# A change to a kernel

A Trainium2 kernel in raw Bass. Each change is traced through the code before it is run; then its result is given, and at the end why.

## The inputs

From the reference program:

~~~python
D_MODEL = 1024
BATCH = 1
SEQ = 256
DEPTH = 1
CTX_LEN = 256
GRID_W = 64
EPS = 1e-6
HG_HEADS = 4
HG_DK = 128
HG_DV = 128
HG_KDIM = HG_HEADS * HG_DK
HG_WIDTH = HG_HEADS * HG_DV
CHUNK = 32
HY_WIDTH = 512
HY_SHORT = 3
HY_EMB = 33
HY_FILTER_HIDDEN = 64
HY_FILTER_SCALE = 0.05
HY_DECAY_TARGET = 1e-2
HY_FAST_PCT = 0.3
HY_SLOW_PCT = 1.5
SPLIT_POINTS = (HG_KDIM, 2 * HG_KDIM, 3 * HG_KDIM, 3 * HG_KDIM + HG_WIDTH,
                3 * HG_KDIM + 2 * HG_WIDTH, 3 * HG_KDIM + 2 * HG_WIDTH + 3 * HY_WIDTH)
IN_WIDTH = 3 * HG_KDIM + 2 * HG_WIDTH + 3 * HY_WIDTH + 2 * D_MODEL
N_GROUPS = 4
EXPERTS_PER_GROUP = 8
TOP_K = 2
D_EXPERT = 512
F32 = jnp.float32
DEPTH_2 = 2
N_RET_HEADS = 4
RET_HEAD_DIM = 128
N_GLA_HEADS = 4
GLA_KEY_DIM = 64
GLA_VAL_DIM = 128
GLA_GATE_RANK = 16
GLA_GATE_NORM = 16.0
D_FF = 4 * D_MODEL
CHUNK_2 = 64
ROPE_BASE = 10000.0
LN2 = 0.6931471805599453
RET_W = N_RET_HEADS * RET_HEAD_DIM
GLA_K = N_GLA_HEADS * GLA_KEY_DIM
MIX_W = RET_W + GLA_V
def setup_inputs(seed=0):
    out = dict(first_inputs(seed))
    for name, value in second_inputs(seed + 1).items():
        if name != "x":
            out[name + "_2"] = value
    return out
def setup_inputs(seed=0):
    import zlib
    import numpy as np
    out = dict(_drawn_inputs(seed))
    spreads = {}
    factors = {'ctx': 8.0,
     'c_ctx': 8.0,
     'ada_b': 3.046,
     'norm1_g': 3.208,
     'hgrn_lb': 4.907,
     'hgrn_norm_g': 6.71,
     'hy_conv_b': 8.0,
     'hy_filt_b1': 3.816,
     'hy_filt_freq1': 5.273,
     'hy_filt_freq2': 6.138,
     'moe_router_g_b': 28.287,
     'moe_router_e_b': 24.729,
     'norm1_g_2': 4.085,
     'gla_gate_b_2': 3.722,
     'gla_norm_g_2': 8.0,
     'norm2_g_2': 4.344,
     'final_g_2': 2.712,
     'norm2_g': 2.979}
    for name, (base, spread) in spreads.items():
        noise = np.random.default_rng([zlib.crc32(name.encode()), seed]).standard_normal(out[name].shape)
        drawn = base * np.exp(spread * noise) if base else spread * noise
        out[name] = jnp.asarray(drawn.astype(out[name].dtype))
    for name, factor in factors.items():
        out[name] = (out[name] * factor).astype(out[name].dtype)
    return out
~~~

## The kernel

This version passes the check below. Parts that the changes do not touch are left out, as marked.

~~~python
from contextlib import ExitStack
import numpy as np
import concourse.bass as bass
from concourse import mybir
F32 = mybir.dt.float32
F32R = mybir.dt.float32r
BF16 = mybir.dt.bfloat16
I32 = mybir.dt.int32
ALU = mybir.AluOpType
ACT = mybir.ActivationFunctionType
AX = mybir.AxisListType
P = 128
# ... lines 13 to 49 left out
def tables():
# ... lines 51 to 63 left out
    ident = np.eye(P, dtype=f)
# ... lines 65 to 69 left out
    t["base"] = np.ascontiguousarray(np.concatenate([ident, ones, r32f, r32b, fold], axis=1))
# ... lines 71 to 118 left out
def build(nc, T, out):
    ctx = ExitStack()
    with ctx:
# ... lines 122 to 124 left out
        def S(name):
            if name not in sems:
                sems[name] = ctx.enter_context(nc.semaphore(name))
            return sems[name]
        base = sb("base", [P, 2 * P + 2 * L + 16])
# ... lines 130 to 152 left out
        ps = [ctx.enter_context(nc.psum_tensor(f"bank{b}", [P, 512], F32))[:, :] for b in range(8)]
        ident, ones = base[:, 0:P], base[:, P:2 * P]
        fold = base[:, 2 * P + 2 * L:2 * P + 2 * L + 16]
        r32 = [base[:, 2 * P:2 * P + L], base[:, 2 * P + L:2 * P + 2 * L]]
# ... lines 157 to 388 left out
        ROWT = [b2t[:, 2688:2944], b2t[:, 2944:3200]]
        COLT = b2t[:, 3200:3204]
        gmask = A(18564, 256).bitcast(I32).rearrange("p (a b) -> p a b", a=2)
        lgam = A(18820, 24)
        ROT = A3(23968, 4, L)
        def halves(flat):
            return flat.rearrange("p (a b) -> p a b", a=2)
        first_w, second_w = [A3(22944, 2, L), A3(23456, 2, L)], [halves(mrow[0]), halves(RS[:, :])]
        third_w = [[A3(18848, 2, L), A3(19360, 2, L)], [X[:, 0:2, L:2 * L], X[:, 2:4, L:2 * L]]]
        fourth_w = [[A3(19872, 2, L), A3(20384, 2, L)], [X[:, 4:6, L:2 * L], X[:, 6:8, L:2 * L]]]
        WD_RQD = [[first_w, second_w, third_w[l], fourth_w[l]] for l in range(LAYERS)]
        RVD = [A(20896 + 512 * b, 512).rearrange("p (d k v) -> p d k v", d=2, k=2) for b in range(2)]
        RKN = [A3(21920 + 256 * b, 2, P) for b in range(2)]
        RST = [A3(22432 + 256 * b, 2, P) for b in range(2)]
        RSC = [A3(23968 + 512 * b, 2, L) for b in range(3)]
        OQ = A3(2048, 4, 512)
        RMU = et[:, 48:64]
        GT1 = [H[:, 2 * d:2 * d + 2, :] for d in range(2)]
        GLg = [H[:, 4 + 2 * d:6 + 2 * d, :] for d in range(2)]
        GQM, GQD = GT1, GLg
        GKE = [A3(0, 2, 512), A3(4096, 2, 512)]
        GKM = [A3(18848, 2, 512), A3(5120, 2, 512)]
        GKN = [A3(20896, 4, L), A3(19872, 4, L)]
        GST = [A(o, 768).rearrange("p (n t v) -> p n t v", n=3, t=2) for o in (21920, 1024)]
        GSC = [A3(22944, 16, P), A3(2048, 16, P)]
        GEND = [et[:, 32:40], et[:, 40:48]]
        GOQ = A3(4096, 4, 512)
        YTh = AR3(0, 8, 512)
        YTl = [AR3(12288, 4, 512), AR3(22944, 4, 512)]
        WOh = ar_r[:, 18848:22944]
        OUT_BANK = (6, 7, 2, 3, 0, 1, 2, 3)
        def side_of(l, h, side):
            return (2 * h + side, 2 * h + side) if l == 0 else (2 * RT_H + h, h)
        HA = A3(0, 4, 512)
        HAl = AR3(0, 4, 512)
        HAh = AR3(2048, 4, 512)
        Hh = AR3(18848, KT, 512)
        W1h, W2h = ar_r[:, 4096:8192], ar_r[:, 8192:12288]
        NEXTh = [W1h[:, 0:2048], W1h[:, 2048:4096], ar_r[:, 12288:14336], ar_r[:, 22944:24992]]
        MLP_BANK = (4, 5, 2, 3)
        CSIL, CPROD = A3(12288, 2, D), A3(22944, 2, D)
        W1h_cols, W2h_rows = W1h.rearrange("p (k n) -> p k n", k=KT), W2h.rearrange("p (k n) -> p k n", k=4)
        TURNED = (0, 2, 1, 3)
        def blocks_added(call):
            return KT - 4 if call == 5 else KT - 2
        def added_before(call):
            earlier = {0: (), 1: (0,), 4: (0, 1), 5: (0, 1, 4), 6: (0, 1, 4, 5), 7: (0, 1, 4, 5, 6)}[call]
            return sum(blocks_added(c) - 1 for c in earlier)
        AHEAD = 3
        REST = [(k, 0) for k in range(AHEAD)] + [(k, s) for k in range(AHEAD, KT) for s in (1, 0)]
        def mlp_chunks(l, u, m, i):
            per = (4, 2)[l]
            return (MLP0, MLP1)[l] + per * u + (per - 1) * m, i * (32 if l == 0 else 16), i * 2 * per, per
        def phase_end(eng, name, wait=True):
            eng.drain().then_inc(S("phase"), 1)
            if wait:
                eng.wait_ge(S("phase"), 4 * (PHASES.index(name) + 1))
        class NextHigh:
            def __init__(self, j):
                self.parts = [h.rearrange("p (k n) -> p k n", k=4) for h in NEXTh[2 * j:2 * j + 2]]
            def __getitem__(self, at):
                rows_, k, c = at
                return self.parts[k // 4][rows_, k % 4, c]
        @block.tensor
        def _(pe):
            pend = [0]
            tiles = [0]
            def mm(o, l, r, start=True, stop=True, inc=None):
                ins = nc.tensor.matmul(o, l, r, start=start, stop=stop, skip_group_check=True)
                if inc is not None:
                    ins.then_inc(S(inc), 1)
                elif pend[0]:
                    ins.then_inc(used, pend[0])
                    pend[0] = 0
                return ins
            def mm3(o, w, x, start, stop, inc=None):
                mm(o, w[0], x[0], start, False)
                mm(o, w[0], x[1], False, False)
                mm(o, w[1], x[0], False, stop, inc)
            def tr(o, i, inc=None):
# ... lines 469 to 477 stand in the diff
                    pend[0] = 0
            def chunk_in(n, turns=0):
                pe.wait_ge(full[n % RING], arrived(n) + turns)
            def chunk_used(slots=1):
                flush()
                pend[0] = slots
            def tile_bank(nb=4):
                t = tiles[0]
                tiles[0] += 1
                if t >= 4:
                    pe.wait_ge(S("tile_free"), t - 3)
                return ps[(t + 1) % 4]
            def stat(call, k, n=2 * L, src=None, bank=6):
                pe.wait_ge(S("squares"), 8 * call + k + 1)
                mm(ps[bank][:, 0:n], ones, (H if src is None else src)[:, k, 0:n], k == 0, k == KT - 1, "sum_ready" if k == KT - 1 else None)
            def sums(call, n, bank=6):
                m = blocks_added(call)
                pe.wait_ge(S("squares_added"), added_before(call) + m - 1)
                for k in (0, *range(m, KT)):
                    if k:
                        pe.wait_ge(S("squares"), 8 * call + k + 1)
                    mm(ps[bank][:, 0:n], ones, H[:, k, 0:n], k == 0, k == KT - 1, "sum_ready" if k == KT - 1 else None)
            def ada(n, g, bank, v=0, V=1, ncols=512, turns=0, blk=1, release=True):
                o = ps[bank]
                chunk_in(n, turns)
                if v == 0:
                    pe.wait_ge(S("ada_out"), g + 1)
                for k in range(KT):
                    q, w = 32 * (k % 4), 14 + 16 * k - 2 * v
                    mm(o[q:q + 32, 0:ncols], silc[blk][:, w:w + 32], as_cols(n, ncols)[:, k, :], v == 0 and k < 4, v == V - 1 and k >= 4,
                       inc="ada_rows" if v == V - 1 and k == KT - 1 else None)
                if release:
                    chunk_used()
            def ada_turn(g, bank, row, V=1, ncols=512):
                pe.wait_ge(S("ada_rows_out"), g + 1)
                m = ncols // P
                for t in range(m):
                    mm(ps[bank][:, 2 * V * t:2 * V * (t + 1)], mrow[row][:, t * P:(t + 1) * P], fold[:, 0:2 * V],
                       inc="ada_turned" if t == m - 1 else None)
            def filters(d):
                for tb in range(2):
                    mm(ps[1 + tb], f_h2[0:64, tb * P:(tb + 1) * P], f_w3[0:64, d * 512:(d + 1) * 512], inc="filt_mm" if tb else None)
            def spectrum(d):
                pe.wait_ge(S("filt_dec"), d + 1)
                for ft in range(4):
                    o = ps[(0, 3, 5, 4)[ft]]
                    for tb in range(2):
                        tab = f_fw if d == 0 else f_tab.rearrange("p (a b) -> p a b", a=2)
                        mm(o, tab[:, tb, ft * P:(ft + 1) * P], f_nats[d][:, tb, :], d == 0 and tb == 0, d == 1 and tb == 1,
                           inc="filt_mm" if d and tb else None)
            pe.wait_ge(S("filter_in"), 16 * 4)
            mm(ps[0][0:64, 0:L], f_w1[0:33, :], f_z[0:33, :], inc="filt_mm")
            pe.wait_ge(S("filt_sin"), 1)
            mm(ps[0][0:64, L:2 * L], f_w2[0:64, :], f_h1[0:64, :], inc="filt_mm")
            pe.wait_ge(S("silu_c"), 1)
            ada(0, 0, 6, blk=0)
            flush()
            pe.wait_ge(S("filt_sin"), 2)
            filters(0)
            pe.wait_ge(S("base_in"), 16)
            ada_turn(0, 6, 0)
            pe.wait_ge(S("filt_dec"), 1)
            filters(1)
            spectrum(0)
            ada(1, 1, 7, blk=0)
            flush()
            ada_turn(1, 7, 1)
            sums(0, 2 * L, 1)
            ada(2, 2, 6, blk=0)
            flush()
            ada(3, 3, 7, blk=0)
            flush()
            ada_turn(2, 6, 0)
            ada_turn(3, 7, 1)
            spectrum(1)
            phase_end(pe, "filters", False)
            for j, c in enumerate(WIN_ORDER[:8]):
                n = win(j)
                def turn_rows(t):
                    if (j, t) == (5, 1):
# ... lines 558 to 757 left out
            keep_busy(7, 2)
# ... lines 759 to 780 left out
            def gather(buf, bank, inc):
                for k in range(KT):
                    for part in range(3):
                        for tb in range(TB):
                            mm(ps[bank][:, k * CAP:(k + 1) * CAP], HB[:, part, tb, k * P:(k + 1) * P], SGv[:, buf, tb, :],
# ... lines 786 to 896 left out
            for l, first, mlp in ((0, L0, MLP0), (1, L1, MLP1)):
# ... lines 898 to 961 left out
                        mm(ps[6 + side][:, sblk * L:(sblk + 1) * L], RK[:, h, side * L + sblk * P:side * L + (sblk + 1) * P],
                           RQ[:, h, side * L:(side + 1) * L], inc="r_scores" if sblk else None)
                def variance(h, bank):
                    pe.wait_ge(S("r_sq"), 4 * l + h + 1)
                    mm(ps[bank][:, 0:W], ones, OQ[:, h, 0:W], inc="r_var")
                keys_turned(0)
                for side in sides:
                    scores(0, side)
                for d in range(2):
                    for t in range(2):
                        mm(ps[(5, 1, 2, 3)[2 * d + t]], GUP[0:32, d, t * P:(t + 1) * P], DT[0:32, :], inc="gate_mm")
                for h in range(RT_H):
                    b = h % 2
                    c = l * RT_H + h
                    pe.wait_ge(S("rk_out"), c + 1)
                    pe.wait_ge(S("r_prep"), c + 1)
                    for d in range(2):
                        for tb in range(2):
                            mm(ps[4][:, L + d * P:L + (d + 1) * P], RKN[b][:, tb, :], RVD[b][:, d, tb, :], tb == 0, tb == 1,
                               "r_state" if (d, tb) == (1, 1) else None)
                    if h:
                        pe.wait_ge(S("gate_out"), 4 * l + h + 1)
                    for side in sides:
                        q, i = side_of(l, h, side)
                        pe.wait_ge(S("r_decayed"), q + 1)
                        if h < RT_H - 1:
                            scores(h + 1, side)
                        for sblk in range(2):
                            mm(ps[h][:, side * L:(side + 1) * L], RV[:, side * 2 + sblk, h * P:(h + 1) * P], RSC[i % 3][:, sblk, :],
                               (side, sblk) == (0, 0), sblk == 1 and side == 1, inc="r_intra" if sblk else None)
                    pe.wait_ge(S("r_state_out"), c + 1)
                    for d in range(2):
                        mm(ps[h][:, 0:L], RST[b][:, d, :], WD_RQD[l][h][1][:, d, :], False, d == 1, inc="r_head" if d else None)
                    if h < RT_H - 1:
                        keys_turned(h + 1)
                    if h:
                        pe.wait_ge(S("r_inverse" if h > 1 else "gate_out"), 4 * l + (h - 1 if h > 1 else 1))
                        variance(h - 1, 5)
                nx = 4 if l == 0 else 2
                order = ([2, 3, 0, 1], [3, 2, 1, 0])
                TB_, SB_ = (6, 4), (4, 6)
                def g_keys(d):
                    pe.wait_ge(S("gke_ready"), 2 * l + d + 1)
                    for ch in range(4):
                        for t in range(2):
                            tr(ps[TB_[d] + ch // 2][:, (ch % 2) * L + t * P:(ch % 2) * L + (t + 1) * P], GKE[d][:, t, ch * P:(ch + 1) * P],
                               "gk_turned" if (ch, t) in ((1, 1), (3, 1)) else None)
                def half_of(part):
                    return range(2 * part, min(nx, 2 * part + 2))
                def g_scores(d, part):
                    g = 2 * l + d
                    pe.wait_ge(S("gq_ready"), 2 * g + 1)
                    if part and nx == 4:
                        pe.wait_ge(S("g_masked"), (0, 8, 16, 20)[g] + 4)
                    for ch in half_of(part):
                        for h in range(4):
                            r = slice(64 * (h % 2), 64 * (h % 2) + 64)
                            k = ch * 2 + h // 2
                            mm(ps[SB_[d] + h % 2][:, (k % 4) * P:(k % 4 + 1) * P], GKM[d][r, h // 2, ch * P:(ch + 1) * P],
                               GQM[d][r, h // 2, ch * P:(ch + 1) * P], inc="g_scores" if h == 3 else None)
                def g_updates(d):
                    pe.wait_ge(S("gk_out"), 2 * (2 * l + d + 1))
                    for n, ch in enumerate(order[d][:3]):
                        for h in range(4):
                            r = slice(64 * (h % 2), 64 * (h % 2) + 64)
                            mm(ps[TB_[d] + n // 2][r, (n % 2) * L + (h // 2) * P:(n % 2) * L + (h // 2 + 1) * P],
                               GKN[d][:, ch, h * 64:(h + 1) * 64], GV[:, ch, h * P:(h + 1) * P], inc="g_update" if h == 3 else None)
                def g_intra(d, part):
                    pe.wait_ge(S("g_masked"), (0, 8, 16, 20)[2 * l + d] + (8 if part and nx == 4 else 4))
                    for ch in half_of(part):
                        for h in range(4):
                            mm(ps[h][:, ch * P:(ch + 1) * P], GV[:, ch, h * P:(h + 1) * P], GSC[d][:, (h % 2) * 8 + ch * 2 + h // 2, :], (d, ch) == (0, 0), False)
                def g_inter(d):
                    for n, ch in enumerate(order[d]):
                        if n == 0 or ch >= nx:
                            continue
                        pe.wait_ge(S("g_state"), 3 * (2 * l + d) + n)
                        for h in range(4):
                            r = slice(64 * (h % 2), 64 * (h % 2) + 64)
                            mm(ps[h][:, ch * P:(ch + 1) * P], GST[d][r, n - 1, h // 2, :], GQD[d][r, h // 2, ch * P:(ch + 1) * P], False, (d, n) == (1, 3),
# ... lines 1042 to 1055 stand in the diff
                g_scores(1, 0)
                g_updates(1)
                g_scores(1, 1)
                g_intra(1, 0)
                g_intra(1, 1)
                pe.wait_ge(S("gq_ready"), 4 * l + 4)
                g_inter(1)
                w_out = as_cols(first + 16)
                woh, wol = WOh.rearrange("p (k n) -> p k n", k=KT), as_cols(first + 17, slot=low)
                def out_tile(t, ks):
                    c = slice((t % 4) * P, (t % 4 + 1) * P)
                    for k in ks:
                        done = "w_out_mm" if k == KT - 1 else None
                        if t < 4:
                            mm(ps[OUT_BANK[t]][:, 0:W], w_out[:, k, c], YT[:, k, 0:W], k == 0, k == KT - 1, done)
                        else:
                            mm3(ps[OUT_BANK[t]][:, 0:W], (woh[:, k, c], wol[:, k, c]), (YTh[:, k, 0:W], YTl[k // 4][:, k % 4, 0:W]),
                                k == 0, k == KT - 1, done)
                def g_sum(h):
                    pe.wait_ge(S("g_sq"), 4 * l + h + 1)
                    if h >= 2:
                        pe.wait_ge(S("g_inverse"), 4 * l + h - 1)
                    mm(ps[4 + h % 2][:, 0:W], ones, GOQ[:, h, 0:W], inc="g_sum")
                g_sum(0)
                g_sum(1)
                chunk_in(first + 16)
                out_tile(0, (0, 1))
                g_sum(2)
                out_tile(0, (2, 3))
                g_sum(3)
                phase_end(pe, f"l{l}_att", False)
                out_tile(1, (0, 1, 2, 3))
                for k in range(4, KT):
                    pe.wait_ge(S("y_ready"), 10 * l + k + 1)
                    for t in range(2):
                        out_tile(t, (k,))
                for t in range(2, KT):
                    if t == 4:
                        pe.wait_ge(S("y_ready"), 10 * l + KT + 2)
                    if t >= 6:
                        pe.wait_ge(S("w_out_added"), 8 * l + t - 3)
                    out_tile(t, range(KT))
                    if t % 4 == 3:
                        chunk_used()
                sums(ncall, W)
                ncall += 1
                phase_end(pe, f"l{l}_out", wait=False)
                if l:
                    keep_busy(7, 2)
                pe.wait_ge(S("phase"), 4 * (PHASES.index(f"l{l}_out") + 1))
                def mlp_pair(i):
                    n = mlp
                    turns = i * (32 if l == 0 else 16)
                    for u in range(2):
                        j = i * 2 + u
                        opening = (i, u) == (0, 0)
                        def hid(nt, k):
                            c = slice(nt * P, (nt + 1) * P)
                            mm3(ps[nt][:, 0:W], (W1h_cols[:, k, c], as_cols(n, slot=low)[:, k, c]), (Hh[:, k, 0:W], Hl[:, k, 0:W]),
                                k == 0, k == KT - 1, "hid_mm" if k == KT - 1 else None)
                        early = opening and l == 0
                        if early:
                            for a in range(2):
                                ada(n + 1 + a, 7, 7, a, 2, ADA_COLS, release=False)
                        if opening or l == 0:
                            pe.wait_ge(S("w1_split"), 16 * l + 2 * j + 2)
                        if opening:
                            w1 = (W1h_cols, as_cols(n, slot=low))
                            for k in range(KT):
                                pe.wait_ge(S("normed"), 40 + 32 * l + (2 - l) * (k + 1))
                                for nt in range(3):
                                    for a in range(2):
                                        mm(ps[nt][:, 0:W], w1[a][:, k, nt * P:(nt + 1) * P], Hh[:, k, 0:W], (k, a) == (0, 0), False)
                                pe.wait_ge(S("h_split"), 8 + 16 * l + 8 + k + 1)
                                for nt in range(3):
                                    mm(ps[nt][:, 0:W], w1[0][:, k, nt * P:(nt + 1) * P], Hl[:, k, 0:W], False, k == KT - 1,
                                       "hid_mm" if k == KT - 1 else None)
                        elif l:
                            for k in range(KT):
                                if k % 4 == 0:
# ... lines 1136 to 1174 left out
                if l == 0:
                    keep_busy(0, 3)
                pe.wait_ge(S("phase"), 4 * (PHASES.index(f"l{l}_mlp") + 1))
        @block.scalar
        def _(act):
# ... lines 1180 to 1192 left out
            def mean_root(call, N, bank=6, o=RS):
                act.wait_ge(S("sum_ready"), call + 1)
                link(A_(o[:, 0:N], ps[bank][:, 0:N], ACT.Ln, bias=vec("eps")))
# ... lines 1196 to 1214 left out
            def ada_rows(g, bank, row, ncols=512):
                act.wait_ge(S("ada_rows"), g + 1)
                A_(mrow[row][:, 0:ncols], ps[bank][:, 0:ncols], ACT.Copy).then_inc(S("ada_rows_out"), 1)
# ... lines 1218 to 1431 left out
            for l in range(LAYERS):
# ... lines 1433 to 1481 left out
                def head_inverse(h, bank):
                    act.wait_ge(S("r_var"), l * RT_H + h + 1)
                    rsqrt(OQ[:, h, 0:W], ps[bank][:, 0:W], P).then_inc(S("r_inverse"), 1)
# ... lines 1485 to 1605 left out
        def _(pool):
# ... lines 1607 to 1619 left out
            bring(base[:, :], T["base"], "base_in")
# ... lines 1621 to 1654 left out
            for l in range(LAYERS):
# ... lines 1656 to 1682 left out
                pool.wait_ge(S("y_ready"), 10 * l + 4)
# ... lines 1684 to 1691 left out
                pool.wait_ge(S("y_ready"), 10 * l + KT + 2)
# ... lines 1693 to 1713 left out
        def _(dve):
# ... lines 1715 to 1723 left out
            def take_chunk(b, g, bank, c0, V=1, ncols=512):
# ... lines 1725 to 1728 left out
                nc.vector.tensor_tensor(mod[:, b, bass.ds(c0, V_), :].rearrange("p (v t) s -> p v t s", v=V),
                                        ps[bank][:, 0:2 * V_].rearrange("p (t v s) -> p v t s", t=m, v=V),
# ... lines 1731 to 2126 left out
            for l in range(LAYERS):
# ... lines 2128 to 2176 left out
                def head_norm(h):
                    dve.wait_ge(S("r_inverse"), l * 4 + h + 1)
                    link(V.tensor_tensor(OQ[:, h, 0:W], ps[h][:, 0:W], OQ[:, h, 0:W], ALU.mult))
                    V.tensor_tensor(YT[:, h, 0:W], YT[:, h, 0:W], OQ[:, h, 0:W], ALU.mult).then_inc(S("y_ready"), 1)
# ... lines 2181 to 2222 left out
                            V.tensor_copy(GST[d][:, 0], U).then_inc(S("g_state"), 1)
# ... lines 2224 to 2227 left out
                        V.tensor_tensor(GST[d][:, n], GST[d][:, n], U, ALU.add).then_inc(S("g_state"), 1)
# ... lines 2229 to 2258 left out
                for h in range(4):
                    dve.wait_ge(S("g_inverse"), 4 * l + h + 1)
                    link(V.tensor_tensor(GOQ[:, h, 0:W], ps[h][:, 0:W], GOQ[:, h, 0:W], ALU.mult))
                    V.scalar_tensor_tensor(YT[:, 4 + h, 0:W], GOQ[:, h, 0:W], vec("gla_g", l), YT[:, 4 + h, 0:W], ALU.mult, ALU.mult)\
                        .then_inc(S("y_ready"), 1)
# ... lines 2264 to 2275 left out
                i.then_inc(S("y_ready"), 1)
                dve.wait_ge(S("y_ready"), 10 * l + KT + 1)
                V.tensor_tensor(low(n), slot(n), WOh.bitcast(F32), ALU.subtract).then_inc(S("y_ready"), 1)
# ... lines 2279 to 2353 left out
    I = {k: np.asarray(v) for k, v in inputs.items()}
# ... lines 2355 to 2402 left out
~~~

## The check

Each version is built for the chip and then run in the instruction-level simulator with its race detector on. The run must end, and the outputs must be finite and agree with the reference within bounds. A version can fail by a data race, a semaphore race, a deadlock, NaN or inf, wrong values, a read of memory that it has not written, or a refusal by the build. The simulator fills memory that was never written with NaN and refuses most reads of bytes that still belong to an earlier tile.

## Change 1, to the kernel above

~~~diff
--- before.py
+++ after.py
@@ -469,9 +469,9 @@
                 ins = nc.tensor.transpose(o, i, ident)
                 if inc is not None:
                     ins.then_inc(S(inc), 1)
-            def keep_busy(bank, n):
+            def keep_busy(bank, n, a=0):
                 for _ in range(n):
-                    mm(ps[bank], ident, base[:, 0:512])
+                    mm(ps[bank][:, a:512], ident, base[:, a:512])
             def flush():
                 if pend[0]:
                     pe.drain().then_inc(used, pend[0])
@@ -1042,14 +1042,18 @@
                                "g_out" if (d, n) == (1, 3) else None)
                 g_keys(0)
                 pe.wait_ge(S("y_ready"), 10 * l + 1)
+                keep_busy(0, 2)
                 variance(RT_H - 1, 0)
                 pe.wait_ge(S("r_inverse"), 4 * l + 3)
                 g_scores(0, 0)
                 g_updates(0)
                 g_scores(0, 1)
+                keep_busy(7, 4 if l == 0 else 3, 256)
                 pe.wait_ge(S("y_ready"), 10 * l + 4)
                 g_intra(0, 0)
                 g_intra(0, 1)
+                if l:
+                    keep_busy(4, 2)
                 pe.wait_ge(S("gq_ready"), 4 * l + 2)
                 g_inter(0)
                 g_keys(1)
~~~

### Trace

1. The diff, hunk by hunk.
 - `keep_busy` gains `a=0`; it writes `ps[bank][:, a:512]` from `ident` and `base[:, a:512]`.
 - After the wait `y_ready >= 10 * l + 1`: two matmuls over all of bank 0.
 - After `g_scores(0, 1)`: four (l = 0) or three (l = 1) matmuls into bank 7, columns 256:512.
 - After `g_intra(0, 1)`, only at l = 1: two matmuls over all of bank 4.
 No semaphore, wait or buffer is added.

2. Operands. `base` is `[P, 2 * P + 2 * L + 16]`; L = 256 gives 784 columns, so 256:512 is inside. PE waits for `base_in` at 16 before `ada_turn(0, 6, 0)`, and those bytes are there from then on. Output and moving operand are both 512 wide, or both 256, within one bank. Older calls use a = 0 and give the same slices as before. The form is legal.

3. Does the `inc=None` path upset `used`? `mm` attaches a pending count to the first matmul without an increment. If a count were pending, a busy matmul would carry it. The Trainium skill's tensor-engine page says matmuls complete in program order, so that release still follows the earlier chunk readers. It closes.

4. Bank 0. Is head 0's output still wanted? It is accumulated in `ps[0]` by the intra and state matmuls. `head_norm(0)` reads `ps[h][:, 0:W]`, links to the product, and the product increments `y_ready`. Each layer makes 4 + 4 + 2 = 10 increments, so 1 at l = 0 and 11 at l = 1 mean head 0 is finished. An earlier reader that makes the square is covered too: `variance(0)` waited `r_sq >= 4 * l + 1`, and its sum feeds the inverse that `head_norm(0)` waits for. The busy matmuls stand after the `y_ready` wait.

5. After them `variance(3, 0)` writes `ps[0][:, 0:W]` with `start=True`, so it overwrites the identity product. Its `r_var` increment follows in the same queue. `g_intra(0, 0)` starts bank 0 again at `(d, ch) == (0, 0)`, after `y_ready >= 10 * l + 4`, by which `head_norm(3)` has consumed the variance. No group in bank 0 is open across the new writes.

6. Bank 7, columns 256:512. `g_keys(0)` puts chunk 2 at 0:256 and chunk 3 at 256:512 of bank 7 (`TB_[0] + ch // 2`). `g_updates(0)` waits `gk_out >= 2` at l = 0 and `>= 6` at l = 1, both halves of that direction, before writing. Updates n = 0 and 1 fill bank 6; n = 2 fills bank 7 at `(2 % 2) * L`, thus 0:256. The busy matmuls therefore miss the live update bytes, and the keys they overwrite are gone. Retention scores in `ps[6 + side]` were released by `r_decayed` before the last heads' intra matmuls.

7. Can `start=True` on bank 7 spoil the update? The PSUM page says it clears bits over the bank, not data. Each update matmul is a complete start/stop group, with nothing to add later. The values survive.

8. Could VectorE read `U` for n = 2 while PE writes the other half of bank 7? No printed line orders the two, and the PSUM page warns that the same bank and quadrant collide even at disjoint columns. The reader's wait lines are left out. The printed code already has this pattern: `g_updates` increments `g_update` after n = 0 in bank 6, 0:256, and goes on to n = 1 in bank 6, 256:512, without a wait. `g_scores` likewise increments per chunk while later chunks fill other columns of the same two banks. If readers start per increment, the check accepts disjoint columns in a bank; this is a residual risk, with no byte overlap.

9. Bank 4 at l = 1. `nx` is 2, so `half_of(0)` is 0,1 and `half_of(1)` is empty. Direction 0 scores fill banks 4 and 5 with k = 0..3, all 512 columns. `g_intra(0, 0)` waits `g_masked >= 16 + 4 = 20`. The next direction starts at 20, so four increments are exactly this direction's whole masking: two chunks by two banks. Nothing in bank 4 is wanted after that wait. At l = 0 this call is absent.

10. Next use of bank 4 is `g_keys(1)` (`TB_[1] = 4`), transposes later in the same queue that overwrite what they later expose. Bank 7 is next written by `g_scores(1, ...)` (`SB_[1] = 6`), also later on PE. Banks 0 to 3 keep their open `g_intra` groups; the bank 4 and 7 starts cannot clear their bits.

11. Does a hang arise? No wait moved or appeared; the new matmuls end without one. Counts of `g_scores`, `g_update` and `r_var` are unchanged.

12. The riskiest access is the bank 7 write beside a possible read of 0:256. The column arithmetic in `g_updates` and the `gk_out` wait close it for bytes; bank sharing alone remains open. The other two writes close by `y_ready` and `g_masked`. The forecast is a pass, with a bank conflict as the alternative.

Verdict before the run: it passes the check (chance of passing: 89 in 100).

### Result

The version failed with a data race.

~~~text
PsumBankConflict: PSUM bank conflict (core 0): DVE READ(bank7) and the earlier PE WRITE(bank7) both use PSUM bank 7, partitions 0-31, and nothing orders them: the earlier instruction is PE instruction #5009 and engine DVE is only synchronized with PE instructions through #5005.
Prior Instruction I-6373 :  PE Matmult out=[dt.float32@bank7_set+256:[[512, 128], [1, 256]]] in=[dt.float32@base_set+256:[[784, 128], [1, 256]], dt.float32@base_set:[[784, 128], [1, 128]]] start_tensor_calc=True stop_tensor_calc=True tile_size=(128, 128) tile_position=(0, 0) 
Current Instruction I-14433 : DVE TensorTensor wait:S[dve_own]>=166 out=[dt.float32@arena_set+22432:[[25600, 128], [1, 256]]] in=[dt.float32@arena_set+22432:[[25600, 128], [1, 256]], dt.float32@bank7_set:[[512, 128], [1, 256]]] op=AluOpType.add  update:S[g_state]++1
~~~

## Trying a fix

Step 8 left this open: #5009 is a bank 7 filler at columns 256:512, and the DVE add at `arena_set+22432`, `GST[0][:, 2]`, reads 0:256, synchronized only through #5005. PE must wait for that add's own `g_state` increment, the third per direction; both layers need it.

~~~diff
--- before.py
+++ after.py
@@ -1049,4 +1049,5 @@
                 g_updates(0)
                 g_scores(0, 1)
+                pe.wait_ge(S("g_state"), 6 * l + 3)
                 keep_busy(7, 4 if l == 0 else 3, 256)
                 pe.wait_ge(S("y_ready"), 10 * l + 4)
~~~

`6 * l + 3` equals the count `g_inter(0)` already awaits at n = 3, so the last bank 7 read precedes the fillers in both layers. Moving that wait earlier risks a deadlock, but PE signals nothing between the two places: `g_intra` has no increment, and no slots are pending there. The bank 0 and bank 4 fillers keep their `y_ready` and `g_masked` waits. A hidden conflict through a left-out reader is the remaining risk. Chance of passing: 90 in 100.

The patched version passed the check.

The run confirms that the wait orders the fillers behind the add's read; the patched version was not run on a chip. It cures the fault and keeps all three fillers. The price is order: PE cannot issue the bank 7 fillers before the third state, and `g_intra(0, 0)`, which needs no state, stands behind that wait too.

## Why change 1 failed

The deciding rule is the message's: same bank and partitions with nothing ordering them. The Trainium skill's PSUM page states it as bank × quadrant, disjoint columns included.

A chip would be exposed too: that page measures TensorE writes against VectorE reads raising `PSUM_COLLISION` and mostly returning wrong data. Whether the two accesses would meet there in this kernel is not shown.

The trace in hindsight. Step 8 found the exact pair, then dismissed it: "If readers start per increment, the check accepts disjoint columns in a bank". That condition was never established. The bank 6 neighbours prove nothing, because a reader may wait for a later increment; the PSUM page cited in the same step already refuses disjoint columns.

The printed code showed the missing order. The bank 7 filler follows `g_scores(0, 1)`, and only later does `g_inter(0)` execute `pe.wait_ge(S("g_state"), 3 * (2 * l + d) + n)`. Without the filler, the next bank 7 write is in `g_scores(1, 0)`, behind the n = 3 wait: 3 at l = 0, 9 at l = 1. The patched version asks for the same counts before the filler.

Step 6 answered only byte overlap, and step 7 only the accumulation bits. Step 12 named bank sharing as open yet ranked it below a pass. Two other counts hold: ten `y_ready` increments per layer, and `g_masked` 20 for bank 4.

To carry over. When a matmul is added in a PSUM bank, find what orders it against every other engine's reads and writes of that bank and quadrant, before it and after it. Disjoint columns do not replace that order.
